# A change to a kernel

A Trainium2 kernel in Tile for eight cores. Each change is traced through the code before it is run; then its result is given, and at the end why.

## The inputs

From the reference program:

~~~python
D_MODEL = 1024
BATCH = 1
SEQ = 256
DEPTH = 1
ATT_HEADS = 8
ATT_HEAD_DIM = D_MODEL // ATT_HEADS
ATT_WIDTH = ATT_HEADS * ATT_HEAD_DIM
MOBA_BLOCK = 256
MOBA_TOPK = 3
Q_CHUNK = 16
REL_BUCKETS = 32
REL_MAX_DIST = 128
ML_HEADS = 4
ML_HEAD_DIM = D_MODEL // ML_HEADS
ML_WIDTH = ML_HEADS * ML_HEAD_DIM
ML_CHUNK = 64
CONV_WIDTH = 4
EPS = 1e-6
NEG_INF = -1e30
SPLIT = [ATT_WIDTH] * 4 + [ML_WIDTH] * 5 + [ML_HEADS, ML_HEADS] + [D_MODEL, D_MODEL]
D_IN = sum(SPLIT)
SPLIT_IDX = tuple(int(i) for i in np.cumsum(SPLIT)[:-1])
kernel_name = 'moba_mlstm_gated_hybrid'
_drawn_inputs = setup_float32
def setup_float32(seed: int = 0) -> dict:
    key = jax.random.key(0)
    ks = jax.random.split(key, 18)
    f32 = jnp.float32
    def nrm(k, shape, s):
        return jax.random.normal(k, shape, f32) * s
    D = D_MODEL
    return {
        'x': nrm(ks[0], (BATCH, SEQ, D), 1.0),
        'c': nrm(ks[1], (BATCH, D), 1.0),
        'w_ada': nrm(ks[2], (DEPTH, D, 3 * D), 0.5 * D ** -0.5),
        'b_ada': nrm(ks[3], (DEPTH, 3 * D), 0.02),
        'norm_w': 1.0 + nrm(ks[4], (DEPTH, D), 0.02),
        'w_in': nrm(ks[5], (DEPTH, D, D_IN), D ** -0.5),
        'q_norm_w': 1.0 + nrm(ks[6], (DEPTH, ATT_HEAD_DIM), 0.02),
        'k_norm_w': 1.0 + nrm(ks[7], (DEPTH, ATT_HEAD_DIM), 0.02),
        'rel_bias': nrm(ks[8], (REL_BUCKETS, ATT_HEADS), 0.5),
        'conv_w': nrm(ks[9], (DEPTH, CONV_WIDTH, 2 * ML_WIDTH), CONV_WIDTH ** -0.5),
        'conv_b': nrm(ks[10], (DEPTH, 2 * ML_WIDTH), 0.02),
        'b_igate': nrm(ks[11], (DEPTH, ML_HEADS), 0.1),
        'b_fgate': jnp.linspace(3.0, 6.0, ML_HEADS, dtype=f32)[None, :] + nrm(ks[12], (DEPTH, ML_HEADS), 0.1),
        'ml_norm_w': 1.0 + nrm(ks[13], (DEPTH, ML_WIDTH), 0.02),
        'w_att_proj': nrm(ks[14], (DEPTH, ATT_WIDTH, D), ATT_WIDTH ** -0.5),
        'w_ml_proj': nrm(ks[15], (DEPTH, ML_WIDTH, D), ML_WIDTH ** -0.5),
        'w_out': nrm(ks[16], (DEPTH, D, D), D ** -0.5),
    }
def setup_float32(seed=0):
    import zlib
    import numpy as np
    out = dict(_drawn_inputs(seed))
    spreads = {}
    factors = {'b_ada': 3.751,
     'norm_w': 8.0,
     'q_norm_w': 8.0,
     'k_norm_w': 8.0,
     'rel_bias': 2.821,
     'conv_b': 8.0,
     'b_igate': 8.0,
     'ml_norm_w': 8.0}
    for name, (base, spread) in spreads.items():
        noise = np.random.default_rng([zlib.crc32(name.encode()), seed]).standard_normal(out[name].shape)
        drawn = base * np.exp(spread * noise) if base else spread * noise
        out[name] = __import__('jax').numpy.asarray(drawn.astype(out[name].dtype))
    for name, factor in factors.items():
        out[name] = (out[name] * factor).astype(out[name].dtype)
    return out
def setup_inputs():
    return {k: jnp.asarray(v).astype(jnp.bfloat16) for k, v in setup_float32(0).items()}
~~~

## The kernel

This version passes the check below.

~~~python
import numpy as np
from concourse import bass, mybir
BF = mybir.dt.bfloat16
F32 = mybir.dt.float32
ALU = mybir.AluOpType
ACTF = mybir.ActivationFunctionType
AX = mybir.AxisListType
ALL8 = ("core_a", "core_b", "hbm")
PAIR = ("core_a", "core_b")
BIG = 1e30
EPS = 1e-6
def input_shard_spec():
    return {
        "c": (None, ALL8),
        "w_ada": (None, ALL8, None),
        "w_att_proj": (None, None, ALL8),
        "w_ml_proj": (None, None, ALL8),
        "w_out": (None, None, ALL8),
        "rel_bias": (None, PAIR),
        "ml_norm_w": (None, PAIR),
    }
def _bucket(n):
    nf = np.maximum(n, 1).astype(np.float32)
    large = 16 + (np.log(nf / np.float32(16)) / np.float32(np.log(8.0)) * np.float32(16)).astype(np.int32)
    return np.where(n < 16, n, np.minimum(large, 31))
def _onehot():
    d = 255 - np.arange(512)
    oh = np.zeros((33, 512), np.float32)
    b = _bucket(np.maximum(d, 0))
    for m in range(512):
        if d[m] >= 0:
            oh[b[m], m] = -1.0
        else:
            oh[32, m] = 1.0
    return oh
def kernel(tc, ins, outs):
    nc = tc.nc
    with (
        tc.sbuf_pool(name="c", bufs=1) as cp,
        tc.sbuf_pool(name="w", bufs=1) as wp,
        tc.psum_pool(name="ps", bufs=1) as pp,
    ):
        ada_all = cp.tile([128, 8, 16], F32, name="ada_all")
        adg_all = cp.tile([128, 8, 8], F32, name="adg_all")
        gat = [cp.tile([128, 8, 2, 128], BF, name=f"gat{t}") for t in range(2)]
        ygat = [cp.tile([128, 8, 128], BF, name=f"ygat{t}") for t in range(2)]
        ofin = [cp.tile([128, 8, 128], BF, name=f"ofin{t}") for t in range(2)]
        tick = cp.tile([128, 8, 1], F32, name="tick")
        shared = [ada_all[:], adg_all[:], tick[:]] + [a[:] for g in (gat, ygat, ofin) for a in g]
        with tc.collective(replica_groups=[list(range(8))], shared_outs=shared, sems=9) as cc:
            with tc.manual_schedule():
                _body(tc, nc, ins, outs[0][0], cp, wp, pp, cc, ada_all, adg_all, gat, ygat, ofin, tick)
def _body(tc, nc, ins, out, cp, wp, pp, cc, ada_all, adg_all, gat, ygat, ofin, tick):
    import ml_dtypes
    V, S, P, T = nc.vector, nc.scalar, nc.gpsimd, nc.tensor
    x = ins["x"][0]
    w_in = ins["w_in"][0].rearrange("(k p) n -> p k n", p=128)
    oh_c = nc.inline_tensor(_onehot().astype(ml_dtypes.bfloat16), "oh_c")
    sems = cc.sems
    def sb(shape, dt, name):
        return cp.tile(shape, dt, name=name)
    def pf(name, b):
        return pp.tile([128, 512], F32, name=name, tag=f"b{b}")
    def ph(name, b):
        return pf(name, b)[:, 0:256]
    def bcast(dst, src, sem, pat):
        return cc.remote_dma_broadcast_einops(dst, src, remote_sem=sem, repeat=pat)
    ccol = sb([128, 1], BF, "ccol")
    wada = wp.tile([128, 3072], BF, name="wada")
    rows = sb([32, 128], BF, "rows")
    rows2 = sb([16, 128], BF, "rows2")
    rows3 = sb([8, 128], BF, "rows3")
    xt = sb([128, 2, 1024], BF, "xt")
    xv = x.rearrange("(t p) d -> p t d", p=128)
    sy = nc.sync
    sy.dma_start(out=wada[:, 0:2048], in_=ins["w_ada"][0][:, 0:2048])
    sy.dma_start(out=ccol[:], in_=ins["c"].rearrange("o (p q) -> p (o q)", q=1))
    sy.dma_start(out=rows[8:32, :], in_=ins["b_ada"].rearrange("o (k p) -> (o k) p", p=128))
    sy.dma_start(out=rows[0:8, :], in_=ins["norm_w"].rearrange("o (k p) -> (o k) p", p=128))
    sy.dma_start(out=xt[:, 0, :], in_=xv[:, 0, :])
    sy.dma_start(out=xt[:, 1, :], in_=xv[:, 1, :])
    zer = sb([128, 256], BF, "zer")
    V.memset(zer[:], 0.0)
    big1 = sb([128, 1], F32, "big1")
    V.memset(big1[:], 3e38)
    actw = sb([128, 1], F32, "actw")
    S.activation(out=actw[:], in_=big1[:], func=ACTF.Exp, scale=-1.0)
    pid = nc.partition_id()
    par = pid % 2
    j = pid // 2
    base = j * 256 + (1 - par) * 4096
    cw = ins["conv_w"][0].rearrange("t (s n) -> (t s) n", s=2)
    for c in range(2):
        sy.dma_start(out=rows2[8 * c : 8 + 8 * c, :], in_=cw[:, bass.ds(j * 256 + c * 128, 128)])
    wif = wp.tile([128, 8, 8], BF, name="wif")
    gb = sb([1, 8], BF, "gb")
    sy.dma_start(out=gb[:, 0:4], in_=ins["b_igate"][:, :])
    sy.dma_start(out=gb[:, 4:8], in_=ins["b_fgate"][:, :])
    ones = sb([128, 256], BF, "ones")
    V.memset(ones[:], 1.0)
    onesf = sb([128, 128], F32, "onesf")
    V.memset(onesf[:], 1.0)
    rel = sb([33, 2], BF, "rel")
    V.memset(rel[:], BIG)
    ub = sb([128, 4, 259], BF, "ub")
    V.memset(ub[:, :, 0:3], 0.0)
    vs = sb([128, 2, 257], BF, "vs")
    V.memset(vs[:, :, 256:257], 1.0)
    rsc = sb([1, 256], F32, "rsc")
    V.memset(rsc[:], 0.0)
    def asel(out_, in_, cmp_, fill, base_, step):
        P.affine_select(out=out_, in_=in_, pattern=[[step, 128]], compare_op=cmp_, fill=fill, base=base_, channel_multiplier=-step if base_ == 0 else 1)
    ohs = sb([33, 512], BF, "ohs")
    P.dma_start(out=ohs[:], in_=oh_c[:, :])
    P.dma_start(out=rel[0:32, :], in_=ins["rel_bias"][:, :])
    ident = sb([128, 128], BF, "ident")
    asel(ident[:], zer[:, 0:128], ALU.not_equal, 1.0, 0, -1)
    mhalf = sb([128, 8], F32, "mhalf")
    P.memset(mhalf[:], -0.5)
    ident32 = sb([128, 128], BF, "ident32")
    asel(ident32[:], zer[:, 0:128], ALU.not_equal, 32.0, 0, -1)
    P.dma_start(out=rows3[2:3, :], in_=ins["q_norm_w"][:, :])
    P.dma_start(out=rows3[3:4, :], in_=ins["k_norm_w"][:, :])
    P.dma_start(out=rows3[0:2, :], in_=ins["ml_norm_w"].rearrange("o (k p) -> (o k) p", p=128))
    identf = sb([128, 128], F32, "identf")
    V.tensor_copy(identf[:], ident[:])
    def warm(n, h):
        pw = ph(f"pw{nc.next_id()}", h)
        for _ in range(n):
            T.matmul(pw[:], lhsT=zer[:, 0:128], rhs=zer[:], start=True, stop=True)
    warm(11, 7)
    pcols = ph("pcols", 0)
    pada = ph("pada", 1)
    T.matmul(pcols[:, 0:32], lhsT=rows[:], rhs=ident[0:32, 0:32], start=True, stop=True)
    cols = sb([128, 32], F32, "cols")
    V.tensor_copy(cols[:], pcols[:, 0:32])
    for m in range(16):
        T.matmul(pada[:, m : m + 1], lhsT=wada[:, m * 128 : (m + 1) * 128], rhs=ccol[:], start=True, stop=True)
    ada_mine = sb([128, 16], F32, "ada_mine")
    am = V.scalar_tensor_tensor(out=ada_mine[:], in0=cols[:, 8:24], scalar=0.125, in1=pada[:, 0:16], op0=ALU.mult, op1=ALU.add)
    inc = bcast(ada_all[:], ada_mine[:], sems[0], "R p f -> S p R f")
    ss = sb([128, 2], F32, "ss")
    rst = sb([128, 2], F32, "rst")
    dg = sb([128, 2, 128], BF, "dg")
    sq = sb([128, 2, 1024], BF, "sq")
    cols2 = sb([128, 16], F32, "cols2")
    warm(8, 7)
    pe_ = pf("pe_", 3)
    T.matmul(pe_[0:2, :], lhsT=rel[:], rhs=ohs[:], start=True, stop=True)
    pcols2 = ph("pcols2", 2)
    T.matmul(pcols2[:, 0:16], lhsT=rows2[:], rhs=ident[0:16, 0:16], start=True, stop=True)
    warm(10, 7)
    ss2 = sb([128, 2, 2], F32, "ss2")
    for t in range(2):
        S.activation(out=sq[:, t, 0:512], in_=xt[:, t, 0:512], func=ACTF.Square, accum_out=ss2[:, t, 0:1])
        xh = xt[:, t, 512:1024]
        V.tensor_tensor_reduce(out=sq[:, t, 512:1024], in0=xh, in1=xh, scale=1.0, scalar=1024 * EPS, op0=ALU.mult, op1=ALU.add, accum_out=ss2[:, t, 1:2])
        V.tensor_add(ss[:, t : t + 1], ss2[:, t, 0:1], ss2[:, t, 1:2])
        P.tensor_tensor(out=rst[:, t : t + 1], in0=ss[:, t : t + 1], in1=mhalf[:, 0:1], op=ALU.pow)
    V.tensor_copy(cols2[:], pcols2[:, 0:16])
    ers = sb([2, 512], BF, "ers")
    S.copy(out=ers[:], in_=pe_[0:2, :])
    hank = sb([128, 2, 256], BF, "hank")
    wt = {}
    def load(name, cols_, n):
        w = wp.tile([128, 8, n], BF, name=name)
        d = sy.dma_start(out=w[:], in_=cols_)
        wt[name] = w
        return d
    first = load("w0", w_in[:, :, bass.ds(base, 256)], 256)
    tc.add_manual_dep(
        first.ins, am.ins.name, mybir.DependencyInfo(mybir.DependencyClass.Sync, mybir.DependencyReason.DATA), reason="exchange first"
    )
    sy.dma_start(out=wif[:], in_=w_in[:, :, 9216:9224])
    load("w1", w_in[:, :, bass.ds(base + 1024, 256)], 256)
    cbv = ins["conv_b"].rearrange("o (s n) -> o s n", s=2)
    for i in range(2):
        sy.dma_start(out=rows3[4 + 2 * i : 6 + 2 * i, :], in_=cbv[:, i, bass.ds(j * 256, 256)].rearrange("o (c p) -> (o c) p", p=128))
    for h in range(2):
        e_ = ers[h : h + 1, :]
        sy.dma_start(out=hank[:, h, :], in_=bass.AP(tensor=e_.tensor, offset=e_.offset, ap=[list(e_.ap[0]), [1, 128], [1, 256]]))
    load("w4", w_in[:, :, bass.ds(base + 4096, 256)], 256)
    load("w2", w_in[:, :, bass.ds(base + 2048, 256)], 256)
    sy.dma_start(out=wada[:, 2048:3072], in_=ins["w_ada"][0][:, 2048:3072])
    load("w3", w_in[:, :, bass.ds(base + 3072, 256)], 256)
    load("wga", w_in[:, :, bass.ds(pid * 128 + 9224, 128)], 128)
    load("wgm", w_in[:, :, bass.ds(pid * 128 + 10248, 128)], 128)
    load("watt", ins["w_att_proj"][0].rearrange("(k p) n -> p k n", p=128), 128)
    load("wml", ins["w_ml_proj"][0].rearrange("(k p) n -> p k n", p=128), 128)
    load("wout", ins["w_out"][0].rearrange("(k p) n -> p k n", p=128), 128)
    cdiag = sb([128, 16, 128], BF, "cdiag")
    def diag(e, i):
        if e is S:
            S.activation(out=cdiag[:, i, :], in_=ident[:], func=ACTF.Copy, scale=cols2[:, i : i + 1])
        else:
            e.tensor_scalar(out=cdiag[:, i, :], in0=ident[:], scalar1=cols2[:, i : i + 1], scalar2=None, op0=ALU.mult)
    cc.wait_inc(sems[0], inc, acquire=[ada_all[:]])
    ada = sb([128, 24], F32, "ada")
    V.tensor_reduce(out=ada[:, 0:16], in_=ada_all[:].rearrange("p r c -> p c r"), axis=AX.X, op=ALU.add)
    acol = sb([128, 8], F32, "acol")
    V.scalar_tensor_tensor(out=acol[:], in0=ada[:, 8:16], scalar=1.0, in1=cols[:, 0:8], op0=ALU.add, op1=ALU.mult)
    for i in range(4):
        diag(S, 2 * i)
    for t in range(2):
        V.tensor_scalar(out=dg[:, t, :], in0=ident32[:], scalar1=rst[:, t : t + 1], scalar2=None, op0=ALU.mult)
    diag(V, 8)
    diag(V, 10)
    diag(V, 12)
    hT = sb([128, 8, 256], BF, "hT")
    for k2 in range(4):
        px = pf(f"px{k2}", (4, 5, 6, 0)[k2])
        for kk in range(2):
            k = 2 * k2 + kk
            for t in range(2):
                T.matmul(px[:, kk * 256 + t * 128 : kk * 256 + (t + 1) * 128], lhsT=xt[:, t, k * 128 : (k + 1) * 128], rhs=dg[:, t, :], start=True, stop=True)
        for kk in range(2):
            k = 2 * k2 + kk
            src = px[:, kk * 256 : (kk + 1) * 256]
            if k2 % 2 == 0:
                V.tensor_scalar(out=hT[:, k, :], in0=src, scalar1=acol[:, k : k + 1], scalar2=ada[:, k : k + 1], op0=ALU.mult, op1=ALU.add)
            else:
                S.activation(out=hT[:, k, :], in_=src, func=ACTF.Identity, scale=acol[:, k : k + 1], bias=ada[:, k : k + 1])
    KO = (0, 2, 1, 3, 4, 6, 5, 7)
    tri = sb([128, 128], BF, "tri")
    asel(tri[:], zer[:, 0:128], ALU.is_ge, BIG, 0, 1)
    anti = sb([128, 128], BF, "anti")
    asel(anti[:], zer[:, 0:128], ALU.not_equal, 1.0, -127, 1)
    trib = sb([128, 128], BF, "trib")
    asel(trib[:], ones[:, 0:128], ALU.is_ge, 0.0, 0, 1)
    mine = [sb([128, 2, 128], BF, f"mine{t}") for t in range(2)]
    z2 = sb([128, 2, 256], BF, "z2")
    thz = sb([128, 2, 256], BF, "thz")
    cols3 = sb([128, 8], F32, "cols3")
    def proj_T(p_, w, c0):
        for k in range(8):
            T.matmul(p_, lhsT=w[:, k, c0 : c0 + 128], rhs=hT[:, k, :], start=(k == 0), stop=(k == 7))
    def proj_n(p_, w, t):
        for k in range(8):
            T.matmul(p_, lhsT=hT[:, k, t * 128 : (t + 1) * 128], rhs=w[:, k, :], start=(k == 0), stop=(k == 7))
    def silu2_z(pz, c):
        S.activation(out=thz[:, c, :], in_=pz[:], func=ACTF.Tanh, scale=0.5)
        V.scalar_tensor_tensor(out=z2[:, c, :], in0=thz[:, c, :], scalar=1.0, in1=pz[:], op0=ALU.add, op1=ALU.mult)
    def get_cols3(h):
        p3 = ph(f"p3{nc.next_id()}", h)
        T.matmul(p3[:, 0:8], lhsT=rows3[:], rhs=ident[0:8, 0:8], start=True, stop=True)
        V.tensor_copy(cols3[:], p3[:, 0:8])
    gsel = sb([128, 1], F32, "gsel")
    gdg = sb([128, 128], BF, "gdg")
    gbc = sb([128, 128], BF, "gbc")
    wog = wp.tile([128, 8, 128], BF, name="wog")
    hcb = sb([128, 4], F32, "hcb")
    adg_mine = sb([128, 8], F32, "adg_mine")
    def ada_gate(b):
        padg = ph(f"padg{b}", b)
        for m in range(8):
            T.matmul(padg[:, m : m + 1], lhsT=wada[:, (16 + m) * 128 : (17 + m) * 128], rhs=ccol[:], start=True, stop=True)
        V.scalar_tensor_tensor(out=adg_mine[:], in0=cols[:, 24:32], scalar=0.125, in1=padg[:, 0:8], op0=ALU.mult, op1=ALU.add)
        return bcast(adg_all[:], adg_mine[:], sems[1], "R p f -> S p R f")
    thg = sb([128, 2, 256], BF, "thg")
    sg = sb([128, 2, 256], BF, "sg")
    def gates_y(b0, b1):
        pg = [ph(f"pg0{b0}", b0), ph(f"pg1{b1}", b1)]
        proj_T(pg[0][:], wt["wga"], 0)
        proj_T(pg[1][:], wt["wgm"], 0)
        for g in range(2):
            S.activation(out=thg[:, g, :], in_=pg[g][:], func=ACTF.Tanh, scale=0.5)
            V.tensor_scalar(out=sg[:, g, :], in0=thg[:, g, :], scalar1=0.5, scalar2=0.5, op0=ALU.mult, op1=ALU.add)
    def gate_prep(b):
        V.tensor_reduce(out=ada[:, 16:24], in_=adg_all[:].rearrange("p r c -> p c r"), axis=AX.X, op=ALU.add)
        V.tensor_copy(gsel[:], ada[:, bass.ds(pid + 16, 1)])
        V.tensor_scalar(out=gdg[:], in0=ident[:], scalar1=gsel[:, 0:1], scalar2=None, op0=ALU.mult)
        pgt = ph(f"pgt{nc.next_id()}", b)
        T.matmul(pgt[:, 0:128], lhsT=ones[:, 0:128], rhs=gdg[:], start=True, stop=True)
        S.copy(out=gbc[:], in_=pgt[:, 0:128])
    def gate_w(k0, k1):
        for k in range(k0, k1):
            V.tensor_mul(wog[:, k, :], wt["wout"][:, k, :], gbc[:])
    def send(t):
        return bcast(gat[t][:], mine[t][:], sems[2 + t], "R p c t -> S p R c t")
    with tc.If(par < 1, preferred_fallthrough_block=False) as cmp:
        pq = [ph("pq0", 2), ph("pq1", 3)]
        pk = [ph("pk0", 4), ph("pk1", 5)]
        pif = [ph("pif0", 7), ph("pif1", 1)]
        def gates_if(k, last):
            for t in range(2):
                T.matmul(pif[t][:, 0:8], lhsT=hT[:, k, t * 128 : (t + 1) * 128], rhs=wif[:, k, :], start=False, stop=last)
        for n, k in enumerate(KO):
            for c in range(2):
                T.matmul(pq[c][:], lhsT=wt["w0"][:, k, c * 128 : (c + 1) * 128], rhs=hT[:, k, :], start=(n == 0), stop=(n == 7))
            if n == 3:
                for t in range(2):
                    T.matmul(pif[t][:, 0:8], lhsT=ones[0:1, 0:128], rhs=gb[:], start=True, stop=False)
            if n >= 3:
                gates_if(KO[n - 3], False)
        for n in range(5, 8):
            gates_if(KO[n], n == 7)
        for i in range(8):
            diag(P, 2 * i + 1)
        diag(V, 14)
        def evac(sI, c):
            V.tensor_copy(ub[:, 2 * sI + c, 3:259], (pq, pk)[sI][c][:])
        gs = sb([128, 2, 2], F32, "gs")
        for t in range(2):
            V.tensor_copy(gs[:, t, :].rearrange("p (g o) -> p g o", o=1), pif[t][:, 0:8].rearrange("p (g h) -> p g h", g=2)[:, :, bass.ds(j, 1)])
        fv = gs[:, :, 1]
        ab = sb([128, 2], F32, "ab")
        V.scalar_tensor_tensor(out=ab[:], in0=fv, scalar=-1.0, in1=fv, op0=ALU.mult, op1=ALU.max)
        evac(0, 0)
        evac(0, 1)
        ex = sb([128, 2], F32, "ex")
        S.activation(out=ex[:], in_=ab[:], func=ACTF.Exp, scale=-1.0)
        ln = sb([128, 2], F32, "ln")
        S.activation(out=ln[:], in_=ex[:], func=ACTF.Ln, bias=1.0)
        actw2 = sb([128, 1], F32, "actw2")
        S.activation(out=actw2[:], in_=zer[:, 0:1], func=ACTF.Silu)
        proj_T(pk[0][:], wt["w1"], 0)
        evac(1, 0)
        get_cols3(1)
        proj_T(pk[1][:], wt["w1"], 128)
        evac(1, 1)
        lf = sb([128, 2], F32, "lf")
        lp = sb([128, 2, 2], BF, "lp")
        V.scalar_tensor_tensor(out=lf[:], in0=fv, scalar=0.0, in1=ln[:], op0=ALU.min, op1=ALU.subtract)
        V.tensor_copy(lp[:, :, 0], lf[:])
        V.tensor_sub(lp[:, :, 1], lf[:], lp[:, :, 0])
        mlw = sb([128, 2], F32, "mlw")
        V.tensor_scalar(out=mlw[:], in0=cols3[:, 0:2], scalar1=float(8.0 / np.sqrt(1024 * EPS)), scalar2=None, op0=ALU.mult)
        pc = [[ph("pcq0", 6), ph("pcq1", 0)], [ph("pck0", 2), ph("pck1", 3)]]
        def conv(sI, c):
            pcc = pc[sI][c][:]
            for tap in range(4):
                T.matmul(pcc, lhsT=cdiag[:, 8 * c + 2 * tap + sI, :], rhs=ub[:, 2 * sI + c, tap : tap + 256], start=(tap == 0), stop=(tap == 3))
        qk = sb([128, 2, 2, 256], BF, "qk")
        def act(sI, c):
            i = 2 * sI + c
            S.activation(out=qk[:, sI, c, :], in_=pc[sI][c][:], func=ACTF.Silu, bias=cols3[:, 4 + i : 5 + i])
        conv(0, 0)
        act(0, 0)
        conv(0, 1)
        act(0, 1)
        conv(1, 0)
        act(1, 0)
        pF = ph("pF", 7)
        T.matmul(pF[:, 0:2], lhsT=trib[:], rhs=lp[:, 0, :], start=True, stop=True)
        T.matmul(pF[:, 2:4], lhsT=trib[:], rhs=lp[:, 1, :], start=True, stop=False)
        T.matmul(pF[:, 2:4], lhsT=ones[:, 0:128], rhs=lp[:, 0, :], start=False, stop=True)
        Fc = sb([128, 2], F32, "Fc")
        V.tensor_reduce(out=Fc[:], in_=pF[:, 0:4].rearrange("p (t i) -> p t i", i=2), axis=AX.X, op=ALU.add)
        gg = sb([128, 2], F32, "gg")
        gh = sb([128, 2], BF, "gh")
        V.tensor_sub(gh[:], gs[:, :, 0], Fc[:])
        V.tensor_sub(gg[:], gs[:, :, 0], Fc[:])
        conv(1, 1)
        act(1, 1)
        S.activation(out=actw2[:], in_=zer[:, 0:1], func=ACTF.Exp)
        prow = ph("prow", 1)
        for t in range(2):
            T.matmul(prow[0:1, t * 128 : (t + 1) * 128], lhsT=gh[:, t : t + 1], rhs=ident[:], start=True, stop=True)
        Mr = sb([1, 256], BF, "Mr")
        V.tensor_tensor_scan(out=Mr[:], data0=prow[0:1, :], data1=rsc[:], initial=0.0, op0=ALU.max, op1=ALU.max)
        gcol = sb([128, 2], F32, "gcol")
        V.tensor_scalar(out=gcol[:], in0=gg[:], scalar1=float(-np.log(16.0)), scalar2=None, op0=ALU.add)
        pv = [ph("pv0", 5), ph("pv1", 3)]
        po = [ph("po0", 0), ph("po1", 2)]
        proj_n(pv[0][:], wt["w2"], 0)
        S.copy(out=vs[:, 0, 0:256], in_=pv[0][:])
        incg = ada_gate(3)
        pM = pf("pM", 4)
        one1 = ones[0:1, 0:128]
        T.matmul(pM[:, 0:128], lhsT=one1, rhs=Mr[:, 0:128], start=True, stop=False)
        T.matmul(pM[:, 0:128], lhsT=ident[:], rhs=tri[:], start=False, stop=True)
        T.matmul(pM[:, 128:256], lhsT=one1, rhs=Mr[:, 128:256], start=True, stop=True)
        T.matmul(pM[:, 256:384], lhsT=one1, rhs=Mr[:, 128:256], start=True, stop=False)
        T.matmul(pM[:, 256:384], lhsT=ident[:], rhs=tri[:], start=False, stop=True)
        for t in range(2):
            T.matmul(pF[:, 4 + t : 5 + t], lhsT=Mr[:, t * 128 : (t + 1) * 128], rhs=ones[0:1, 0:1], start=True, stop=True)
        pS = pf("pS", 6)
        for c in range(2):
            T.matmul(pS[:, 0:256], lhsT=qk[:, 1, c, 0:128], rhs=qk[:, 0, c, :], start=(c == 0), stop=(c == 1))
        for c in range(2):
            T.matmul(pS[:, 256:384], lhsT=qk[:, 1, c, 128:256], rhs=qk[:, 0, c, 128:256], start=(c == 0), stop=(c == 1))
        dmat = sb([128, 384], F32, "dmat")
        S.activation(out=dmat[:, 0:256], in_=pM[:, 0:256], func=ACTF.Exp, scale=-1.0, bias=gcol[:, 0:1])
        S.activation(out=dmat[:, 256:384], in_=pM[:, 256:384], func=ACTF.Exp, scale=-1.0, bias=gcol[:, 1:2])
        fm = sb([128, 2], F32, "fm")
        V.tensor_add(fm[:], Fc[:], pF[:, 4:6])
        V.tensor_scalar(out=fm[:], in0=fm[:], scalar1=-2.0, scalar2=None, op0=ALU.mult)
        flo = sb([128, 2], F32, "flo")
        pn = [pf("pn0", 1), pf("pn1", 5)]
        sT = sb([128, 384], BF, "sT")
        tho = sb([128, 2, 256], BF, "tho")
        u = sb([128, 2, 256], BF, "u")
        usq = sb([128, 2, 256], BF, "usq")
        d_ = sb([128, 4], F32, "d_")
        ssu = sb([128, 2], F32, "ssu")
        rr = sb([128, 2], F32, "rr")
        dgu = sb([128, 2, 128], BF, "dgu")
        S.activation(out=flo[:], in_=fm[:], func=ACTF.Exp)
        V.tensor_mul(sT[:], pS[:, 0:384], dmat[:])
        proj_n(po[0][:], wt["w4"], 0)
        S.activation(out=tho[:, 0, :], in_=po[0][:], func=ACTF.Tanh, scale=0.5)
        T.matmul(pn[0][:, 0:257], lhsT=sT[:, 0:128], rhs=vs[:, 0, :], start=True, stop=True)
        proj_n(pv[1][:], wt["w2"], 1)
        def utail(t):
            den = pn[t][:, 256:257]
            V.scalar_tensor_tensor(out=u[:, t, :], in0=tho[:, t, :], scalar=1.0, in1=pn[t][:, 0:256], op0=ALU.add, op1=ALU.mult)
            V.tensor_scalar(out=d_[:, 2 + t : 3 + t], in0=den, scalar1=den, scalar2=flo[:, t : t + 1], op0=ALU.mult, op1=ALU.max)
            V.tensor_tensor_reduce(out=usq[:, t, :], in0=u[:, t, :], in1=u[:, t, :], scale=float(1.0 / (1024 * EPS)), scalar=d_[:, 2 + t : 3 + t], op0=ALU.mult, op1=ALU.add, accum_out=ssu[:, t : t + 1])
            P.tensor_tensor(out=rr[:, t : t + 1], in0=ssu[:, t : t + 1], in1=mhalf[:, 0:1], op=ALU.pow)
        utail(0)
        S.copy(out=vs[:, 1, 0:256], in_=pv[1][:])
        proj_n(po[1][:], wt["w4"], 1)
        S.activation(out=tho[:, 1, :], in_=po[1][:], func=ACTF.Tanh, scale=0.5)
        T.matmul(pn[1][:, 0:257], lhsT=sT[:, 128:256], rhs=vs[:, 0, :], start=True, stop=False)
        T.matmul(pn[1][:, 0:257], lhsT=sT[:, 256:384], rhs=vs[:, 1, :], start=False, stop=True)
        pz = [ph("pz0", 6), ph("pz1", 4)]
        pu = [ph("pu0", 0), ph("pu1", 3)]
        def upart(t):
            V.tensor_scalar(out=dgu[:, t, :], in0=ident[:], scalar1=rr[:, t : t + 1], scalar2=None, op0=ALU.mult)
            for c in range(2):
                T.matmul(pu[t][:, c * 128 : (c + 1) * 128], lhsT=u[:, t, c * 128 : (c + 1) * 128], rhs=dgu[:, t, :], start=True, stop=True)
        def uout(t):
            for c in range(2):
                V.scalar_tensor_tensor(out=mine[t][:, c, :], in0=pu[t][:, c * 128 : (c + 1) * 128], scalar=mlw[:, c : c + 1], in1=z2[:, c, t * 128 : (t + 1) * 128], op0=ALU.mult, op1=ALU.mult)
        upart(0)
        utail(1)
        proj_T(pz[0][:], wt["w3"], 0)
        silu2_z(pz[0], 0)
        proj_T(pz[1][:], wt["w3"], 128)
        upart(1)
        silu2_z(pz[1], 1)
        uout(0)
        uout(1)
        inc_g = [send(t) for t in range(2)]
        gates_y(2, 7)
    with cmp.Else():
        wqk = sb([128, 1], F32, "wqk")
        pq = [ph("bq0", 2), ph("bq1", 3)]
        pk = [ph("bk0", 4), ph("bk1", 5)]
        pr = ph("pr", 7)
        prk = [ph("prk0", 1), ph("prk1", 2)]
        khl = sb([128, 2, 2, 256], BF, "khl")
        qhl = sb([128, 2, 2, 256], BF, "qhl")
        ksq = sb([128, 2, 256], BF, "ksq")
        qsq = sb([128, 2, 256], BF, "qsq")
        nrm = sb([128, 8], F32, "nrm")
        rn = sb([128, 8], F32, "rn")
        rkb = sb([128, 2, 256], F32, "rkb")
        rkd = sb([128, 4, 128], F32, "rkd")
        bias = sb([128, 2, 256], F32, "bias")
        for n, k in enumerate(KO):
            for h in range(2):
                T.matmul(pq[h][:], lhsT=wt["w0"][:, k, h * 128 : (h + 1) * 128], rhs=hT[:, k, :], start=(n == 0), stop=(n == 7))
        def split_q(h):
            S.copy(out=qhl[:, 0, h, :], in_=pq[h][:])
            S.activation(out=qsq[:, h, :], in_=pq[h][:], func=ACTF.Square)
            V.tensor_sub(qhl[:, 1, h, :], pq[h][:], qhl[:, 0, h, :])
        def split_k(h):
            S.activation(out=khl[:, 0, h, :], in_=pk[h][:], func=ACTF.Copy, scale=wqk[:, 0:1])
            S.activation(out=ksq[:, h, :], in_=pk[h][:], func=ACTF.Square)
            V.scalar_tensor_tensor(out=khl[:, 1, h, :], in0=pk[h][:], scalar=wqk[:, 0:1], in1=khl[:, 0, h, :], op0=ALU.mult, op1=ALU.subtract)
        def sums(a, h, o):
            for i in range(2):
                T.matmul(pr[:, o + 2 * h + i : o + 2 * h + i + 1], lhsT=a[:, h, i * 128 : i * 128 + 128], rhs=ones[:, 0:1], start=True, stop=True)
        def rnorm(a, b):
            V.tensor_scalar(out=nrm[:, a:b], in0=pr[:, a:b], scalar1=128 * EPS, scalar2=None, op0=ALU.add)
            P.tensor_tensor(out=rn[:, a:b], in0=nrm[:, a:b], in1=mhalf[:, 0 : b - a], op=ALU.pow)
        def rkdg(h):
            for i in range(2):
                V.tensor_scalar(out=rkd[:, 2 * h + i, :], in0=identf[:], scalar1=rn[:, 4 + 2 * h + i : 5 + 2 * h + i], scalar2=None, op0=ALU.mult)
        def rkbc(h):
            for i in range(2):
                T.matmul(prk[h][:, i * 128 : (i + 1) * 128], lhsT=onesf[:], rhs=rkd[:, 2 * h + i, :], start=True, stop=True)
            S.copy(out=rkb[:, h, :], in_=prk[h][:])
        pLs = [pf("pL0", 6), pf("pL1", 0)]
        def scores(h):
            pL = pLs[h]
            terms = ((0, 0), (0, 1), (1, 0))
            for n, (a, b) in enumerate(terms):
                T.matmul(pL[:, 0:128], lhsT=qhl[:, a, h, 0:128], rhs=khl[:, b, h, 0:128], start=(n == 0), stop=(n == 2))
            for n, (a, b) in enumerate(terms):
                T.matmul(pL[:, 128:384], lhsT=qhl[:, a, h, 128:256], rhs=khl[:, b, h, :], start=(n == 0), stop=(n == 2))
        lg = sb([128, 2, 384], F32, "lg")
        lb = sb([128, 2, 384], F32, "lb")
        mn = sb([128, 4], F32, "mn")
        sm = sb([128, 4], F32, "sm")
        pr_ = sb([128, 2, 384], BF, "pr_")
        dgs = sb([128, 4, 128], BF, "dgs")
        pts = sb([128, 2, 384], BF, "pts")
        def soft(h):
            for t, (a, b, c0) in enumerate(((0, 128, 128), (128, 384, 0))):
                i = 2 * h + t
                V.scalar_tensor_tensor(out=lg[:, h, a:b], in0=pLs[h][:, a:b], scalar=rn[:, 2 * h + t : 2 * h + t + 1], in1=rkb[:, h, 0 : b - a], op0=ALU.mult, op1=ALU.mult)
                V.tensor_tensor_reduce(out=lb[:, h, a:b], in0=lg[:, h, a:b], in1=bias[:, h, c0:256], scale=1.0, scalar=big1[:, 0:1], op0=ALU.add, op1=ALU.min, accum_out=mn[:, i : i + 1])
                S.activation(out=pr_[:, h, a:b], in_=lb[:, h, a:b], func=ACTF.Exp, scale=-1.0, bias=mn[:, i : i + 1], accum_out=sm[:, i : i + 1])
        def soft2(h, pT):
            V.reciprocal(sm[:, 2 * h : 2 * h + 2], sm[:, 2 * h : 2 * h + 2])
            for t in range(2):
                V.tensor_scalar(out=dgs[:, 2 * h + t, :], in0=ident[:], scalar1=sm[:, 2 * h + t : 2 * h + t + 1], scalar2=None, op0=ALU.mult)
            for i in range(3):
                T.matmul(pT[:, i * 128 : (i + 1) * 128], lhsT=pr_[:, h, i * 128 : (i + 1) * 128], rhs=dgs[:, 2 * h + (i + 1) // 2, :], start=True, stop=True)
            S.copy(out=pts[:, h, :], in_=pT[:, 0:384])
        get_cols3(0)
        V.tensor_scalar(out=wqk[:], in0=cols3[:, 2:3], scalar1=cols3[:, 3:4], scalar2=float(-np.sqrt(128.0)), op0=ALU.mult, op1=ALU.mult)
        split_q(0)
        split_q(1)
        proj_T(pk[0][:], wt["w1"], 0)
        sums(qsq, 0, 0)
        sums(qsq, 1, 0)
        rnorm(0, 4)
        split_k(0)
        proj_T(pk[1][:], wt["w1"], 128)
        sums(ksq, 0, 4)
        rnorm(4, 6)
        scores(0)
        split_k(1)
        pb = pf("pb", 0)
        for h in range(2):
            T.matmul(pb[:, h * 256 : (h + 1) * 256], lhsT=anti[:], rhs=hank[:, h, :], start=True, stop=True)
        S.copy(out=bias[:].rearrange("p h n -> p (h n)"), in_=pb[:])
        sums(ksq, 1, 4)
        rnorm(6, 8)
        rkdg(0)
        rkbc(0)
        scores(1)
        rkdg(1)
        rkbc(1)
        pv = [ph("bv0", 3), ph("bv1", 4)]
        proj_n(pv[0][:], wt["w2"], 0)
        soft(0)
        S.copy(out=vs[:, 0, 0:256], in_=pv[0][:])
        proj_n(pv[1][:], wt["w2"], 1)
        soft(1)
        incg = ada_gate(3)
        S.copy(out=vs[:, 1, 0:256], in_=pv[1][:])
        pz = [ph("bz0", 5), ph("bz1", 6)]
        proj_T(pz[0][:], wt["w3"], 0)
        soft2(0, pf("pT0", 1))
        silu2_z(pz[0], 0)
        soft2(1, pf("pT1", 2))
        proj_T(pz[1][:], wt["w3"], 128)
        silu2_z(pz[1], 1)
        pO = [ph("pO0", 3), ph("pO1", 0)]
        for h in range(2):
            T.matmul(pO[h][:], lhsT=vs[:, 0, h * 128 : (h + 1) * 128], rhs=pts[:, h, 0:256], start=True, stop=False)
            T.matmul(pO[h][:, 128:256], lhsT=vs[:, 1, h * 128 : (h + 1) * 128], rhs=pts[:, h, 256:384], start=False, stop=True)
        for t in range(2):
            for h in range(2):
                ts = slice(t * 128, (t + 1) * 128)
                V.scalar_tensor_tensor(out=mine[t][:, h, :], in0=pO[h][:, ts], scalar=0.5, in1=z2[:, h, ts], op0=ALU.mult, op1=ALU.mult)
        inc_g = [send(t) for t in range(2)]
        gates_y(4, 7)
    inc_t = bcast(tick[:], big1[:], sems[8], "R p f -> S p R f")
    cc.wait_inc(sems[1], incg, acquire=[adg_all[:]])
    gate_prep(5)
    xs = sb([128, 2, 128], BF, "xs")
    V.tensor_copy(xs[:], xt[:, :, bass.ds(pid * 128, 128)])
    gate_w(0, 8)
    ya = sb([128, 2, 2, 128], F32, "ya")
    ym = [sb([128, 128], BF, f"ym{t}") for t in range(2)]
    inc_y = []
    for t in range(2):
        cc.wait_inc(sems[2 + t], inc_g[t], acquire=[gat[t][:]])
        py = ph(f"py{t}", (6, 1)[t])
        for g, (o, w) in enumerate(((1, wt["watt"]), (0, wt["wml"]))):
            for k in range(8):
                T.matmul(py[:, g * 128 : (g + 1) * 128], lhsT=w[:, k, :], rhs=gat[t][:, 2 * (k // 2) + o, k % 2, :], start=(k == 0), stop=(k == 7))
        V.tensor_mul(ya[:, t], py[:].rearrange("p (g n) -> p g n", g=2), sg[:, :, t * 128 : (t + 1) * 128])
        V.tensor_add(ym[t][:], ya[:, t, 0, :], ya[:, t, 1, :])
        inc_y.append(bcast(ygat[t][:], ym[t][:], sems[4 + t], "R p t -> S p R t"))
    om = [sb([128, 128], BF, f"om{t}") for t in range(2)]
    inc_o = []
    warm(8, 7)
    for t in range(2):
        cc.wait_inc(sems[4 + t], inc_y[t], acquire=[ygat[t][:]])
        pout = ph(f"pout{t}", (3, 4)[t])
        for k in range(8):
            T.matmul(pout[:, 0:128], lhsT=ygat[t][:, k, :], rhs=wog[:, k, :], start=(k == 0), stop=(k == 7))
        V.tensor_add(om[t][:], pout[:, 0:128], xs[:, t, :])
        inc_o.append(bcast(ofin[t][:], om[t][:], sems[6 + t], "R p f -> S p R f"))
    cc.wait_inc(sems[8], inc_t, acquire=[tick[:]])
    ov = out.rearrange("(t p) d -> p t d", p=128)
    for t in range(2):
        cc.wait_inc(sems[6 + t], inc_o[t], acquire=[ofin[t][:]])
        e = sy if t == 0 else S
        e.dma_start(out=ov[:, t, :], in_=ofin[t][:].rearrange("p r f -> p (r f)"))
~~~

## The check

Each version is built for the chip and then run in the instruction-level simulator with its race detector on. The run must end, and the outputs must be finite and agree with the reference within bounds. A version can fail by a data race, a semaphore race, a deadlock, NaN or inf, wrong values, a read of memory that it has not written, or a refusal by the build. The simulator fills memory that was never written with NaN and refuses most reads of bytes that still belong to an earlier tile. Tile gives a tile its slot at its first write; tiles of one tag take their slots in the order in which the code first writes them, while other ready work may be reordered; a deadlock over slots is found when the kernel is built.

## Change 1, to the kernel above

~~~diff
--- before.py
+++ after.py
@@ -1,5 +1,6 @@
 import numpy as np
 from concourse import bass, mybir
+from concourse.libnrt import ArmIdentity
 BF = mybir.dt.bfloat16
 F32 = mybir.dt.float32
 ALU = mybir.AluOpType
@@ -46,11 +47,12 @@
         ygat = [cp.tile([128, 8, 128], BF, name=f"ygat{t}") for t in range(2)]
         ofin = [cp.tile([128, 8, 128], BF, name=f"ofin{t}") for t in range(2)]
         tick = cp.tile([128, 8, 1], F32, name="tick")
-        shared = [ada_all[:], adg_all[:], tick[:]] + [a[:] for g in (gat, ygat, ofin) for a in g]
-        with tc.collective(replica_groups=[list(range(8))], shared_outs=shared, sems=9) as cc:
+        tho = cp.tile([128, 2, 256], BF, name="tho")
+        shared = [ada_all[:], adg_all[:], tick[:], tho[:]] + [a[:] for g in (gat, ygat, ofin) for a in g]
+        with tc.collective(replica_groups=[list(range(8))], shared_outs=shared, sems=10) as cc:
             with tc.manual_schedule():
-                _body(tc, nc, ins, outs[0][0], cp, wp, pp, cc, ada_all, adg_all, gat, ygat, ofin, tick)
-def _body(tc, nc, ins, out, cp, wp, pp, cc, ada_all, adg_all, gat, ygat, ofin, tick):
+                _body(tc, nc, ins, outs[0][0], cp, wp, pp, cc, ada_all, adg_all, gat, ygat, ofin, tick, tho)
+def _body(tc, nc, ins, out, cp, wp, pp, cc, ada_all, adg_all, gat, ygat, ofin, tick, tho):
     import ml_dtypes
     V, S, P, T = nc.vector, nc.scalar, nc.gpsimd, nc.tensor
     x = ins["x"][0]
@@ -179,15 +181,10 @@
     for h in range(2):
         e_ = ers[h : h + 1, :]
         sy.dma_start(out=hank[:, h, :], in_=bass.AP(tensor=e_.tensor, offset=e_.offset, ap=[list(e_.ap[0]), [1, 128], [1, 256]]))
-    load("w4", w_in[:, :, bass.ds(base + 4096, 256)], 256)
+    load("w4", w_in[:, :, bass.ds(j * 256 + 8192, 256)], 256)
     load("w2", w_in[:, :, bass.ds(base + 2048, 256)], 256)
     sy.dma_start(out=wada[:, 2048:3072], in_=ins["w_ada"][0][:, 2048:3072])
     load("w3", w_in[:, :, bass.ds(base + 3072, 256)], 256)
-    load("wga", w_in[:, :, bass.ds(pid * 128 + 9224, 128)], 128)
-    load("wgm", w_in[:, :, bass.ds(pid * 128 + 10248, 128)], 128)
-    load("watt", ins["w_att_proj"][0].rearrange("(k p) n -> p k n", p=128), 128)
-    load("wml", ins["w_ml_proj"][0].rearrange("(k p) n -> p k n", p=128), 128)
-    load("wout", ins["w_out"][0].rearrange("(k p) n -> p k n", p=128), 128)
     cdiag = sb([128, 16, 128], BF, "cdiag")
     def diag(e, i):
         if e is S:
@@ -275,6 +272,36 @@
     def gate_w(k0, k1):
         for k in range(k0, k1):
             V.tensor_mul(wog[:, k, :], wt["wout"][:, k, :], gbc[:])
+    def late_load(name, after=None):
+        d = late[name]()
+        if after is not None:
+            tc.add_manual_dep(
+                d.ins, after.ins.name, mybir.DependencyInfo(mybir.DependencyClass.Sync, mybir.DependencyReason.DATA), reason="exchange first"
+            )
+    late = {
+        "wga": lambda: load("wga", w_in[:, :, bass.ds(pid * 128 + 9224, 128)], 128),
+        "wgm": lambda: load("wgm", w_in[:, :, bass.ds(pid * 128 + 10248, 128)], 128),
+        "watt": lambda: load("watt", ins["w_att_proj"][0].rearrange("(k p) n -> p k n", p=128), 128),
+        "wml": lambda: load("wml", ins["w_ml_proj"][0].rearrange("(k p) n -> p k n", p=128), 128),
+        "wout": lambda: load("wout", ins["w_out"][0].rearrange("(k p) n -> p k n", p=128), 128),
+    }
+    tho_b = sb([128, 2, 256], BF, "tho_b")
+    phys = {}
+    for k in range(128):
+        a = ArmIdentity(k, n=128)
+        phys[a.logical] = a.pa
+    def send_o():
+        for arm in tc.SwitchCoreId(engines=[mybir.EngineType.Pool], n=128):
+            q = phys[arm.logical ^ 1]
+            cc.remote_dma_fused(
+                [
+                    bass.RemoteDMATransfer(
+                        dma_engine_mask=0xFFFF,
+                        srcs=[tho_b[:]],
+                        dsts=[bass.Dst(tho[:], rid=q.rid, pnc=q.pnc, write_sem=sems[9].sem)],
+                    )
+                ]
+            )
     def send(t):
         return bcast(gat[t][:], mine[t][:], sems[2 + t], "R p c t -> S p R c t")
     with tc.If(par < 1, preferred_fallthrough_block=False) as cmp:
@@ -297,6 +324,8 @@
         for i in range(8):
             diag(P, 2 * i + 1)
         diag(V, 14)
+        for name in ("wga", "wgm", "watt", "wml", "wout"):
+            late_load(name)
         def evac(sI, c):
             V.tensor_copy(ub[:, 2 * sI + c, 3:259], (pq, pk)[sI][c][:])
         gs = sb([128, 2, 2], F32, "gs")
@@ -324,7 +353,7 @@
         V.tensor_copy(lp[:, :, 0], lf[:])
         V.tensor_sub(lp[:, :, 1], lf[:], lp[:, :, 0])
         mlw = sb([128, 2], F32, "mlw")
-        V.tensor_scalar(out=mlw[:], in0=cols3[:, 0:2], scalar1=float(8.0 / np.sqrt(1024 * EPS)), scalar2=None, op0=ALU.mult)
+        V.tensor_scalar(out=mlw[:], in0=cols3[:, 0:2], scalar1=float(16.0 / np.sqrt(1024 * EPS)), scalar2=None, op0=ALU.mult)
         pc = [[ph("pcq0", 6), ph("pcq1", 0)], [ph("pck0", 2), ph("pck1", 3)]]
         def conv(sI, c):
             pcc = pc[sI][c][:]
@@ -361,7 +390,6 @@
         gcol = sb([128, 2], F32, "gcol")
         V.tensor_scalar(out=gcol[:], in0=gg[:], scalar1=float(-np.log(16.0)), scalar2=None, op0=ALU.add)
         pv = [ph("pv0", 5), ph("pv1", 3)]
-        po = [ph("po0", 0), ph("po1", 2)]
         proj_n(pv[0][:], wt["w2"], 0)
         S.copy(out=vs[:, 0, 0:256], in_=pv[0][:])
         incg = ada_gate(3)
@@ -388,7 +416,6 @@
         flo = sb([128, 2], F32, "flo")
         pn = [pf("pn0", 1), pf("pn1", 5)]
         sT = sb([128, 384], BF, "sT")
-        tho = sb([128, 2, 256], BF, "tho")
         u = sb([128, 2, 256], BF, "u")
         usq = sb([128, 2, 256], BF, "usq")
         d_ = sb([128, 4], F32, "d_")
@@ -397,24 +424,25 @@
         dgu = sb([128, 2, 128], BF, "dgu")
         S.activation(out=flo[:], in_=fm[:], func=ACTF.Exp)
         V.tensor_mul(sT[:], pS[:, 0:384], dmat[:])
-        proj_n(po[0][:], wt["w4"], 0)
-        S.activation(out=tho[:, 0, :], in_=po[0][:], func=ACTF.Tanh, scale=0.5)
-        T.matmul(pn[0][:, 0:257], lhsT=sT[:, 0:128], rhs=vs[:, 0, :], start=True, stop=True)
+        S.activation(out=actw2[:], in_=zer[:, 0:1], func=ACTF.Silu)
         proj_n(pv[1][:], wt["w2"], 1)
+        S.copy(out=vs[:, 1, 0:256], in_=pv[1][:])
+        cc.wait_inc(sems[9], 16, acquire=[tho[:]])
         def utail(t):
             den = pn[t][:, 256:257]
             V.scalar_tensor_tensor(out=u[:, t, :], in0=tho[:, t, :], scalar=1.0, in1=pn[t][:, 0:256], op0=ALU.add, op1=ALU.mult)
             V.tensor_scalar(out=d_[:, 2 + t : 3 + t], in0=den, scalar1=den, scalar2=flo[:, t : t + 1], op0=ALU.mult, op1=ALU.max)
             V.tensor_tensor_reduce(out=usq[:, t, :], in0=u[:, t, :], in1=u[:, t, :], scale=float(1.0 / (1024 * EPS)), scalar=d_[:, 2 + t : 3 + t], op0=ALU.mult, op1=ALU.add, accum_out=ssu[:, t : t + 1])
             P.tensor_tensor(out=rr[:, t : t + 1], in0=ssu[:, t : t + 1], in1=mhalf[:, 0:1], op=ALU.pow)
-        utail(0)
-        S.copy(out=vs[:, 1, 0:256], in_=pv[1][:])
-        proj_n(po[1][:], wt["w4"], 1)
-        S.activation(out=tho[:, 1, :], in_=po[1][:], func=ACTF.Tanh, scale=0.5)
+        T.matmul(pn[0][:, 0:257], lhsT=sT[:, 0:128], rhs=vs[:, 0, :], start=True, stop=True)
         T.matmul(pn[1][:, 0:257], lhsT=sT[:, 128:256], rhs=vs[:, 0, :], start=True, stop=False)
         T.matmul(pn[1][:, 0:257], lhsT=sT[:, 256:384], rhs=vs[:, 1, :], start=False, stop=True)
+        utail(0)
+        utail(1)
         pz = [ph("pz0", 6), ph("pz1", 4)]
         pu = [ph("pu0", 0), ph("pu1", 3)]
+        def zsilu(c):
+            S.activation(out=z2[:, c, :], in_=pz[c][:], func=ACTF.Silu)
         def upart(t):
             V.tensor_scalar(out=dgu[:, t, :], in0=ident[:], scalar1=rr[:, t : t + 1], scalar2=None, op0=ALU.mult)
             for c in range(2):
@@ -422,13 +450,12 @@
         def uout(t):
             for c in range(2):
                 V.scalar_tensor_tensor(out=mine[t][:, c, :], in0=pu[t][:, c * 128 : (c + 1) * 128], scalar=mlw[:, c : c + 1], in1=z2[:, c, t * 128 : (t + 1) * 128], op0=ALU.mult, op1=ALU.mult)
+        proj_T(pz[0][:], wt["w3"], 0)
+        zsilu(0)
+        proj_T(pz[1][:], wt["w3"], 128)
+        zsilu(1)
         upart(0)
-        utail(1)
-        proj_T(pz[0][:], wt["w3"], 0)
-        silu2_z(pz[0], 0)
-        proj_T(pz[1][:], wt["w3"], 128)
         upart(1)
-        silu2_z(pz[1], 1)
         uout(0)
         uout(1)
         inc_g = [send(t) for t in range(2)]
@@ -520,25 +547,34 @@
         S.copy(out=bias[:].rearrange("p h n -> p (h n)"), in_=pb[:])
         sums(ksq, 1, 4)
         rnorm(6, 8)
+        po = [ph("bo0", 3), ph("bo1", 5)]
+        def gate_o(t):
+            proj_n(po[t][:], wt["w4"], t)
+            return S.activation(out=tho_b[:, t, :], in_=po[t][:], func=ACTF.Tanh, scale=0.5)
+        gate_o(0)
         rkdg(0)
         rkbc(0)
         scores(1)
         rkdg(1)
         rkbc(1)
-        pv = [ph("bv0", 3), ph("bv1", 4)]
+        o_done = gate_o(1)
+        send_o()
+        for name in ("wga", "wgm", "watt", "wml"):
+            late_load(name, o_done)
+        pv = [ph("bv0", 4), ph("bv1", 3)]
         proj_n(pv[0][:], wt["w2"], 0)
         soft(0)
         S.copy(out=vs[:, 0, 0:256], in_=pv[0][:])
         proj_n(pv[1][:], wt["w2"], 1)
         soft(1)
-        incg = ada_gate(3)
+        incg = ada_gate(7)
         S.copy(out=vs[:, 1, 0:256], in_=pv[1][:])
         pz = [ph("bz0", 5), ph("bz1", 6)]
+        soft2(0, pf("pT0", 1))
         proj_T(pz[0][:], wt["w3"], 0)
-        soft2(0, pf("pT0", 1))
-        silu2_z(pz[0], 0)
         soft2(1, pf("pT1", 2))
         proj_T(pz[1][:], wt["w3"], 128)
+        silu2_z(pz[0], 0)
         silu2_z(pz[1], 1)
         pO = [ph("pO0", 3), ph("pO1", 0)]
         for h in range(2):
@@ -547,8 +583,9 @@
         for t in range(2):
             for h in range(2):
                 ts = slice(t * 128, (t + 1) * 128)
-                V.scalar_tensor_tensor(out=mine[t][:, h, :], in0=pO[h][:, ts], scalar=0.5, in1=z2[:, h, ts], op0=ALU.mult, op1=ALU.mult)
+                sent = V.scalar_tensor_tensor(out=mine[t][:, h, :], in0=pO[h][:, ts], scalar=0.5, in1=z2[:, h, ts], op0=ALU.mult, op1=ALU.mult)
         inc_g = [send(t) for t in range(2)]
+        late_load("wout", sent)
         gates_y(4, 7)
     inc_t = bcast(tick[:], big1[:], sems[8], "R p f -> S p R f")
     cc.wait_inc(sems[1], incg, acquire=[adg_all[:]])
~~~

### Trace

1. The hunks in order.
 - `ArmIdentity` is imported.
 - `tho` [128,2,256] BF moves to the top and joins `shared`; `sems=9` becomes 10.
 - `w4` loads from `j * 256 + 8192` on every core, and five loads (`wga`, `wgm`, `watt`, `wml`, `wout`) leave the common part.
 - New: `late_load`, `late`, `tho_b`, `phys`, `send_o` on Pool.
 - If branch: five `late_load` calls after `diag(V, 14)`; `mlw` constant 8 becomes 16; `po` (banks 0, 2) removed; a wait on `sems[9]` for 16; `pn`, `utail`, `pz` reordered; `zsilu` replaces `silu2_z`.
 - Else branch: `po` in banks 3 and 5; `gate_o`, `send_o`, late loads; `pv` banks swapped; `ada_gate(7)`; `soft2` reordered; `wout` loaded after `sent`.

2. The `w4` columns. Four 1024-wide attention segments end at 4096, and five mLSTM segments end at 9216. For par 0 the old offset was base + 4096 = j*256 + 8192, so the mLSTM core's columns are unchanged. Core 2j+1 has the same j as core 2j, so it loads the partner's columns. `x` is not sharded and `ada` is summed from the exchange, so `hT` is the same on both. `tho_b` is therefore the value the partner formerly computed.

3. The scale. `silu2_z` gave (tanh(z/2)+1)*z = 2*silu(z), while `zsilu` gives silu(z). The factor 8 becomes 16, so 16*1 equals 8*2. On the attention core `silu2_z` and the 0.5 stay. This closes by arithmetic.

4. The remote send. On core 2j+1, `arm.logical ^ 1` is 2j. `tho_b[:, 0]` and `tho_b[:, 1]` are written by `gate_o(0)` and `gate_o(1)` before `send_o()`, and nothing writes `tho_b` afterwards. `tho` has no local writer in the If branch now, so only the remote data reaches it. One sender targets each par-0 core, and `cc.wait_inc(sems[9], 16, acquire=[tho[:]])` stands before `utail(0)`. The Trainium skill says of DMA completion that only the full 16 means all data landed. The mask 0xFFFF names 16 engines, and no second transfer shares `sems[9]`. The internals of `remote_dma_fused` are not printed.

5. Can that wait form a cycle? The sender reaches `send_o` after the `sems[0]` exchange, which both branches have already passed. It then needs only local work, `w0`, `w1`, `w4` and `hT` among it. The receiver's `sems[1]` broadcast is issued earlier in its own branch, and the sender waits for `sems[1]` only after the If. No cycle.

6. PSUM in the If branch. Bank 0: `pcq1`, then `pu0`. Bank 2: `pck0`, then `pg02`. Bank 3: `pck1`, `padg3`, `pv1`, `pu1`, in that order of first writes. Bank 1: `prow`, then `pn0`. Bank 5: `pv0`, then `pn1`; `pv0` is copied to `vs` earlier. Bank 6: `pS`, then `pz0`; bank 4: `pM`, then `pz1`. Every predecessor's last read is written before the successor's first write.

7. PSUM in the Else branch. Bank 3: `bq1` (last read `split_q(1)`), `bo0`, `bv1`, `pO0`. Bank 5: `bk1` (last read `split_k(1)`), `bo1`, `bz0`. Bank 4: `bk0`, `bv0`, then `pg04`. Bank 7: `pr` is last read by `rnorm(6, 8)`, then `padg7`, then `pg17`. Banks 1 and 2 go from `prk` to `pT`. `po`'s bank 3 write comes after `split_q`, so the order holds.

8. Operands of the new instructions. ScalarE reads PSUM and writes BF into SBUF in `zsilu` and `gate_o`, both allowed. `pn[0]` needs `sT` and `vs[:, 0]`; `pn[1]` needs `vs[:, 1]`, whose copy is now earlier. `actw2` is allocated before its new Silu use. These close. `tho_b` adds 1 KiB per partition, small growth.

9. The late loads: who writes the bytes, and under which tile? `load` runs `w = wp.tile([128, 8, n], BF, name=name)` and then `wt[name] = w`. Before, each name was loaded once, ahead of the If. Now Python traces both branches. The If trace creates tile A for `watt`, with its DMA, and sets `wt["watt"] = A`. The Else trace creates tile B for the same name and overwrites `wt["watt"] = B`. The same holds for `wga`, `wgm`, `wml` and `wout`.

10. Readers of `wga` and `wgm`. `gates_y(2, 7)` is traced inside the If while `wt` holds A; `gates_y(4, 7)` inside the Else while it holds B. Each branch reads the tile it wrote. These two close.

11. Readers of `watt`, `wml`, `wout`. They stand after the If: `gate_w(0, 8)` reads `wt["wout"][:, k, :]`, and the `py` loop takes `wt["watt"]` and `wt["wml"]`. All are traced after the Else, so they name B on every core. On odd cores the Else ran and B was written. On core 0, 2, 4 or 6 only the If ran: the three DMAs wrote A, and no instruction wrote B.

12. Does a shared slot close it? `wp` has `bufs=1`; if the name is the tag, A and B occupy the same address. A of `watt` has no reader, so it is free for B after its DMA, and the bytes on an even core would hold the right weights. But they were written as A's and are read as B's, whose first write was never executed there. The check refuses most reads of bytes that still belong to an earlier tile. With separate slots, the bytes would be unwritten and filled with NaN. Neither layout gives B a writer on even cores.

13. Does the passing code have a tile of this kind? Tiles crossing the join, such as `mine`, `sg`, `z2` and `adg_mine`, are created once before the If, so both branches write the very tile read later. Repeated names such as `padg3` are consumed inside their own branch. `watt`, `wml` and `wout` are the first tiles created per branch and read after the join.

14. Weighing. The gate exchange, scale and bank orders hold. The remaining fault is on every even core: the first post-If read of `wout` in `gate_w`, then of `watt` and `wml`, goes through a tile that core never wrote. The forecast is a refused read of another tile's bytes. A pass remains possible if ownership follows addresses only; an ordering fault at the join is less likely, since A's DMA has no reader of its own to wait for it.

Verdict before the run: it reads memory that it has not written, or goes out of bounds (chance of passing: 32 in 100).

### Result

The version read memory that it had not written, or went out of bounds.

~~~text
concourse.bass_interp.WorkerFailure: Worker process crashed during simulation: 3 (exit code 1), 7 (exit code 1)
Worker 3 raised RuntimeError: Attempt to read data for sbuf tensor wout_995 (id: 123) accessed memory that's potentially conflicting with
- wout_412 (line 168, id: 77)
(The other workers' errors are in this exception's `raised`, and on stderr.)
~~~

## Trying a fix

Steps 9, 11 and 12 found this: wout_995 is tile B, read after the join, and wout_412 is tile A. Step 12 expected even cores, while workers 3 and 7 crashed; how workers map to cores is not printed. watt and wml share the slip; wga and wgm are also doubled.

~~~diff
--- before.py
+++ after.py
@@ -166,5 +166,5 @@
     wt = {}
     def load(name, cols_, n):
-        w = wp.tile([128, 8, n], BF, name=name)
+        w = wt[name] if name in wt else wp.tile([128, 8, n], BF, name=name)
         d = sy.dma_start(out=w[:], in_=cols_)
         wt[name] = w
@@ -286,4 +286,6 @@
         "wout": lambda: load("wout", ins["w_out"][0].rearrange("(k p) n -> p k n", p=128), 128),
     }
+    for name in late:
+        wt[name] = wp.tile([128, 8, 128], BF, name=name)
     tho_b = sb([128, 2, 256], BF, "tho_b")
     phys = {}
~~~

Each of the five names gets one tile before the If. Both arms load that same tile, and the reads after the join name it too, as with mine and sg. No space is added. The remaining risk is the part the crash hid: the fused send of tho_b, whose count of 16 on sems[9] rests on unprinted internals, and the bank orders. The orders hold on paper, so a pass is likelier than not. Chance of passing: 77 in 100.

The patched version passed the check.

The run confirms that one tile per name, filled by both arms, ends the refused read, and that the banks and the send, which the forecast held open, pass this check; the patched version was not run on a chip. The patch cures the fault and gives up nothing of the change; no run tested either hunk alone. The forecast's "as with mine and sg" is false for `mine`, which is broadcast inside the arms; only `sg` is read after the join.

## Why change 1 failed

The rule, from the check and the message, is that for most reads bytes must be read through the tile that owns them; the same address under another tile is not enough. Before the change, `load` ran once per name ahead of the If, so every core wrote the tile that `gate_w` and the `py` loop read.

Chip: unclear. The shared bytes may hold the right weights, but no printed line shows `gate_w` ordered after the If arm's DMA.

The trace in hindsight. The trace's forecast was right, for the real cause. Steps 9, 11 and 12 decided it.

Step 13 is false in "Tiles crossing the join, such as `mine`, `sg`, `z2` and `adg_mine`": of the four, only `sg` is read after the join; `z2` is read inside the arms, and `mine` and `adg_mine` are broadcast there.

Step 12 left the slot layout open; the message settles that the two `wout` tiles share bytes. Steps 11 and 14 put the fault on even cores; no printed line maps workers to cores, but worker 3's message names `wout_412`, the If arm's tile, which only even cores write. Step 14's reason against an ordering fault does not support it: that the If tile's DMA has no reader means that no printed reader waits for it, which makes such a fault no less likely. Step 4 left the internals of `remote_dma_fused` unseen; the patched version still has that send, so it is no second fault under this check.

To carry over. When a load moves from before an If into both arms, check that both arms write the same tile object that the code after the join reads, since a helper that allocates on each call leaves the name bound to the last-traced arm's tile.
